# A change to a kernel

A Trainium2 kernel in Tile for eight cores. Each change is traced through the code before it is run; then its result is given, and at the end why.

## The inputs

From the reference program:

~~~python
D_MODEL = 1024
BATCH = 1
SEQ = 256
DEPTH = 1
N_META = 16
CONV_CH = D_MODEL
CONV_WIDTH = 31
RET_HEADS = 4
RET_DK = 256
RET_DV = 512
RET_CHUNK = 128
ROPE_BASE = 10000.0
COLS_CONV = 2 * CONV_CH
COLS_Q = RET_HEADS * RET_DK
COLS_K = RET_HEADS * RET_DK
COLS_V = RET_HEADS * RET_DV
COLS_G = RET_HEADS * RET_DV
COLS_GATE = 2 * D_MODEL
PROJ_COLS = COLS_CONV + COLS_Q + COLS_K + COLS_V + COLS_G + COLS_GATE
N_EXPERTS = 32
TOP_K = 4
D_EXPERT = D_MODEL
SWIGLU_LIMIT = 7.0
SWIGLU_ALPHA = 1.702
EXPERT_BLOCK = 128
EPS = 1e-5
kernel_name = "hybrid_conv_retention_moe_block"
_drawn_inputs = setup_float32
def setup_float32(seed: int = 0) -> dict:
    key = jax.random.key(0)
    ks = jax.random.split(key, 24)
    f32 = jnp.float32
    nrm = lambda k, shape, scale: jax.random.normal(k, shape, f32) * scale
    gain = lambda k, shape: 1.0 + 0.02 * jax.random.normal(k, shape, f32)
    return {
        "x": jax.random.normal(ks[0], (BATCH, SEQ, D_MODEL), f32),
        "meta_tokens": nrm(ks[1], (N_META, D_MODEL), 1.0),
        "norm_mix_w": gain(ks[2], (DEPTH, D_MODEL)),
        "w_in": nrm(ks[3], (DEPTH, D_MODEL, PROJ_COLS), D_MODEL ** -0.5),
        "conv_dw_w": nrm(ks[4], (DEPTH, CONV_WIDTH, CONV_CH), CONV_WIDTH ** -0.5),
        "conv_dw_b": nrm(ks[5], (DEPTH, CONV_CH), 0.02),
        "conv_ln_w": gain(ks[6], (DEPTH, CONV_CH)),
        "conv_ln_b": nrm(ks[7], (DEPTH, CONV_CH), 0.02),
        "w_conv_out": nrm(ks[8], (DEPTH, CONV_CH, D_MODEL), CONV_CH ** -0.5),
        "b_conv_out": nrm(ks[9], (DEPTH, D_MODEL), 0.02),
        "ret_gn_w": gain(ks[10], (DEPTH, RET_HEADS * RET_DV)),
        "w_ret_out": nrm(ks[11], (DEPTH, RET_HEADS * RET_DV, D_MODEL), (RET_HEADS * RET_DV) ** -0.5),
        "w_mix_out": nrm(ks[12], (DEPTH, D_MODEL, D_MODEL), D_MODEL ** -0.5),
        "norm_ffn_w": gain(ks[13], (DEPTH, D_MODEL)),
        "w_router": nrm(ks[14], (DEPTH, D_MODEL, N_EXPERTS), D_MODEL ** -0.5),
        "b_router": nrm(ks[15], (DEPTH, N_EXPERTS), 0.01),
        "w_gate_up": nrm(ks[16], (DEPTH, N_EXPERTS, D_MODEL, 2 * D_EXPERT), D_MODEL ** -0.5),
        "b_gate_up": nrm(ks[17], (DEPTH, N_EXPERTS, 2 * D_EXPERT), 0.02),
        "w_down": nrm(ks[18], (DEPTH, N_EXPERTS, D_EXPERT, D_MODEL), D_EXPERT ** -0.5),
        "b_down": nrm(ks[19], (DEPTH, N_EXPERTS, D_MODEL), 0.02),
        "norm_final_w": gain(ks[20], (D_MODEL,)),
    }
def setup_float32(seed=0):
    import zlib
    import numpy as np
    out = dict(_drawn_inputs(seed))
    spreads = {}
    factors = {'b_gate_up': 5.497, 'b_down': 6.367, 'norm_final_w': 2.958}
    for name, (base, spread) in spreads.items():
        noise = np.random.default_rng([zlib.crc32(name.encode()), seed]).standard_normal(out[name].shape)
        drawn = base * np.exp(spread * noise) if base else spread * noise
        out[name] = __import__('jax').numpy.asarray(drawn.astype(out[name].dtype))
    for name, factor in factors.items():
        out[name] = (out[name] * factor).astype(out[name].dtype)
    return out
def setup_inputs():
    return {k: jnp.asarray(v).astype(jnp.bfloat16) for k, v in setup_float32(0).items()}
~~~

## The kernel

This version passes the check below.

~~~python
import numpy as np
import concourse.bass as bass
from concourse import mybir
BF = mybir.dt.bfloat16
F16 = mybir.dt.float16
F32 = mybir.dt.float32
ALU = mybir.AluOpType
ACTF = mybir.ActivationFunctionType
ALL = ("core_a", "core_b", "hbm")
GROUPS = [list(range(8))]
EPS = 1e-5
CAP = 64
RING_A = 23
RING_B = 10
AHEAD = 700000
def input_shard_spec():
    return {
        "conv_dw_w": (None, None, ALL),
        "conv_dw_b": (None, ALL),
        "conv_ln_w": (None, ALL),
        "conv_ln_b": (None, ALL),
        "w_conv_out": (None, None, ALL),
        "b_conv_out": (None, ALL),
        "ret_gn_w": (None, ALL),
        "w_ret_out": (None, ALL, None),
        "w_mix_out": (None, ALL, None),
        "w_gate_up": (None, ALL, None, None),
        "b_gate_up": (None, ALL, None),
        "w_down": (None, ALL, None, None),
        "b_down": (None, ALL, None),
    }
def _tables():
    m = np.arange(128)
    ident = np.eye(128)
    tri = (m[:, None] < m[None, :]).astype(np.float64)
    iota = np.broadcast_to(np.arange(1, CAP + 1, dtype=np.float64), (128, CAP))
    mod16 = (m[:, None] % 16 == np.arange(16)[None, :]).astype(np.float64)
    half = (m[:, None] // 64 == np.arange(2)[None, :]).astype(np.float64)
    pack = np.concatenate([ident, tri, iota, mod16, half], axis=1).astype(np.float16)
    inv = 10000.0 ** (-np.arange(0, 256, 2, dtype=np.float64) / 256)
    ang = inv[:, None] * np.arange(272, dtype=np.float64)[None, :]
    rot = np.concatenate([np.cos(ang), np.sin(ang)], axis=1).astype(np.float16)
    lg = np.log1p(-np.exp2(-5.0 - np.arange(4, dtype=np.float64)))
    d = np.arange(256)[None, :] - m[:, None]
    dec = np.concatenate([np.where(d >= 0, np.exp(g * np.maximum(d, 0)), 0.0) for g in lg]).astype(np.float16)
    d = 16 + np.arange(256)[None, :] - np.arange(16)[:, None]
    small = np.zeros((4, 16, 3, 256))
    for h in range(4):
        small[h, :, 0] = np.exp(lg[h] * d)
        for r in range(8):
            for s in range(2):
                if r // 2 == h:
                    small[h, 2 * r + s, 1, 128 * s:128 * s + 128] = 1.0 / 512
                small[h, 2 * r + s, 2, 128 * s:128 * s + 128] = 1.0 / 1024
    return pack, rot, dec, small.reshape(64, 768).astype(np.float16)
def kernel(tc, ins, outs):
    nc = tc.nc
    V, S, G, T = nc.vector, nc.scalar, nc.gpsimd, nc.tensor
    sync_dep = mybir.DependencyInfo(mybir.DependencyClass.Sync, mybir.DependencyReason.DATA)
    order_dep = mybir.DependencyInfo(mybir.DependencyClass.NoSync, mybir.DependencyReason.DATA)
    pack_np, rot_np, dec_np, small_np = _tables()
    c_pack = nc.inline_tensor(pack_np, name="c_pack_tab")
    c_rot = nc.inline_tensor(rot_np, name="c_rot_tab")
    c_dec = nc.inline_tensor(dec_np, name="c_dec_tab")
    c_small = nc.inline_tensor(small_np, name="c_small_tab")
    pid = nc.sync.partition_id()
    pid_v = nc.vector.partition_id()
    head = pid // 2
    w_in = ins["w_in"][0].rearrange("(k p) n -> p k n", p=128)
    wgu, wdn = ins["w_gate_up"], ins["w_down"]
    with (
        tc.sbuf_pool(name="ring", bufs=RING_A) as ring,
        tc.sbuf_pool(name="keep", bufs=1) as keep,
        tc.psum_pool(name="ps", bufs=8) as pp,
    ):
        def bank(dtype=F32, shape=None):
            return pp.tile(shape or [128, 512], dtype, name="b", tag="b")
        p_recv = keep.tile([128, 2, 1024], F16, name="p_recv")
        x_mine = keep.tile([128, 256], F16, name="x_mine")
        x_all = keep.tile([128, 2, 1024], F16, name="x_all")
        g_mine = keep.tile([32, 32], F32, name="g_mine")
        g_all = keep.tile([128, 2, 32], F32, name="g_all")
        q_recv = [keep.tile([128, 2, 512], F16, name=f"q_recv{h}") for h in range(2)]
        o_mine = keep.tile([128, 256], BF, name="o_mine")
        o_all = [keep.tile([128, 1024], BF, name=f"o_all{h}") for h in range(2)]
        h1 = keep.tile([128, 256], F32, name="h1")
        pack = keep.tile([128, 338], F16, name="pack")
        ident16 = pack[:, 0:128]
        tri16 = pack[:, 128:256]
        iota = pack[:, 256:320]
        mod16 = pack[:, 320:336]
        half16 = pack[:, 336:338]
        zed = keep.tile([128, 240], F16, name="zed")
        same32 = keep.tile([128, 128], F32, name="same32")
        id32 = keep.tile([128, 128], F32, name="id32")
        mix_pool = tc.sbuf_pool(name="mix", bufs=1)
        mx = mix_pool.__enter__()
        x_sb = mx.tile([128, 2, 1024], BF, name="x_sb")
        m_sb = mx.tile([16, 1024], BF, name="m_sb")
        diag = mx.tile([128, 31, 128], BF, name="diag")
        rot = mx.tile([128, 2, 272], F16, name="rot")
        hnT = mx.tile([128, 8, 272], F16, name="hnT")
        dec = mx.tile([128, 256], F16, name="dec")
        small = mx.tile([16, 3, 256], F16, name="small")
        decm = small[:, 0, :]
        selr = small[:, 1, :].rearrange("p (s m) -> p s m", s=2)
        selc = small[:, 2, :].rearrange("p (s m) -> p s m", s=2)
        kT = mx.tile([128, 2, 272], F16, name="kT")
        qT = mx.tile([128, 2, 256], F16, name="qT")
        str_send = mx.tile([2, 512], BF, name="str_send")
        str_recv = mx.tile([16, 2, 256], BF, name="str_recv")
        stc_send = mx.tile([2, 512], BF, name="stc_send")
        stc_recv = mx.tile([16, 2, 256], BF, name="stc_recv")
        yg_mine = mx.tile([128, 512], F16, name="yg_mine")
        yr_send = mx.tile([128, 8, 256], F16, name="yr_send")
        yr_recv = mx.tile([128, 8, 256], F16, name="yr_recv")
        u_mine = mx.tile([128, 256], F16, name="u_mine")
        u_all = mx.tile([128, 8, 256], F16, name="u_all")
        p_send = mx.tile([128, 2, 1024], F16, name="p_send")
        throttled = []
        def load(out, in_):
            d = nc.sync.dma_start(out=out, in_=in_)
            ahead = 0
            for earlier, size in reversed(throttled):
                if ahead >= AHEAD:
                    tc.add_manual_dep(d.ins, earlier.ins.name, sync_dep, reason="pace the loads")
                    break
                ahead += size
            n = 1
            for v in out.shape:
                n *= v
            throttled.append((d, 2 * n))
            return d
        chunks = [0]
        def chunk():
            n = chunks[0]
            chunks[0] += 1
            if n < RING_A + 8 or (n - RING_A - 8) % (RING_A + RING_B) >= RING_B:
                return ring.tile([128, 2048], BF, name="wc", tag="wc")
            return ring2.tile([128, 2048], BF, name="wd", tag="wd")
        def load_cols(first):
            c = chunk()
            cv = c[:].rearrange("p (k n) -> p k n", k=8)
            for h in range(2):
                load(cv[:, 4 * h:4 * h + 4, :], w_in[:, 4 * h:4 * h + 4, bass.ds(first, 256)])
            return cv
        def load_cols2(first, second):
            c = chunk()
            cv = c[:].rearrange("p (k n) -> p k n", k=8)
            load(cv[:, :, 0:128], w_in[:, :, bass.ds(first, 128)])
            load(cv[:, :, 128:256], w_in[:, :, bass.ds(second, 128)])
            return cv
        def load_expert(e):
            gu, dn = [], []
            vv = wgu[0, e].rearrange("(k p) n -> p k n", p=128)
            for k in range(8):
                c = chunk()
                for h in range(2):
                    load(c[:, 1024 * h:1024 * h + 1024], vv[:, k, 1024 * h:1024 * h + 1024])
                gu.append(c)
            if e == 3:
                vv = wdn[0, e].rearrange("(k p) (h n) -> h p k n", p=128, h=2)
                for h in range(2):
                    for k in range(0, 8, 4):
                        c = chunk()
                        cv = c[:].rearrange("p (k n) -> p k n", k=4)
                        for q in range(0, 4, 2):
                            load(cv[:, q:q + 2, :], vv[h, :, k + q:k + q + 2, :])
                        dn += [cv[:, q, :] for q in range(4)]
                return gu, dn
            vv = wdn[0, e].rearrange("(k p) n -> p k n", p=128)
            for k in range(4):
                c = chunk()
                for h in range(2):
                    load(c[:, 1024 * h:1024 * h + 1024], vv[:, 2 * k + h, :])
                    dn.append(c[:, 1024 * h:1024 * h + 1024])
            return gu, dn
        with tc.collective(
            replica_groups=GROUPS,
            shared_outs=[t[:] for t in (str_recv, stc_recv, yr_recv, u_all, p_recv, x_all, g_all, *q_recv, *o_all)],
            sems=11,
        ) as cc:
            S.dma_start(out=pack[:], in_=c_pack[:, :])
            S.preload_act_table_set("natural_log_exp_and_others")
            xv = ins["x"][0].rearrange("(j p) d -> p j d", p=128)
            load(x_sb[:, 0, :], xv[:, 0, :])
            load(x_sb[:, 1, :], xv[:, 1, :])
            load(m_sb[:], ins["meta_tokens"][:, :])
            vec = mx.tile([35, 128], BF, name="vec")
            vecn = mx.tile([8, 128], BF, name="vecn")
            vec2 = mx.tile([64, 128], BF, name="vec2")
            G.dma_start(out=vecn[:], in_=ins["norm_mix_w"][0].rearrange("(t p) -> t p", p=128))
            G.dma_start(out=vec[0:31, :], in_=ins["conv_dw_w"][0])
            G.dma_start(out=vec[31:32, :], in_=ins["conv_dw_b"][:, :])
            G.dma_start(out=vec[32:33, :], in_=ins["conv_ln_w"][:, :])
            G.dma_start(out=vec[33:34, :], in_=ins["conv_ln_b"][:, :])
            G.dma_start(out=vec[34:35, :], in_=ins["b_conv_out"][:, :])
            gnb = mx.tile([128, 2], BF, name="gnb")
            load(rot[:].rearrange("p a b -> p (a b)"), c_rot[:, :])
            wab_c = load_cols2(1024 + pid * 128, pid * 128)
            wk_c = load_cols(3072 + head * 256)
            wq_c = load_cols(2048 + head * 256)
            wv_c = load_cols(4096 + pid * 256)
            load(dec[:], c_dec[bass.ds(head * 128, 128), :])
            load(small[:].rearrange("p s m -> p (s m)"), c_small[bass.ds(head * 16, 16), :])
            wg_c = load_cols(6144 + pid * 256)
            wgt_c = load_cols2(8192 + pid * 128, 9216 + pid * 128)
            wro_c = chunk()
            wro = wro_c[:].rearrange("p (t n) -> p t n", t=2)
            wroi = ins["w_ret_out"][0].rearrange("(p t) n -> p t n", t=2)
            for h in range(2):
                load(wro[:, h], wroi[:, h])
            wcm_c = chunk()
            wco = wcm_c[:, 0:1024].rearrange("p (r n) -> p r n", r=8)
            load(wco, ins["w_conv_out"][0].rearrange("(r p) n -> p r n", p=128))
            wmx = wcm_c[:, 1024:2048]
            load(wmx, ins["w_mix_out"][0])
            x_own = keep.tile([128, 256], BF, name="x_own")
            xo = ins["x"][0].rearrange("(j s i) (q f) -> s j q i f", j=2, s=8, q=4)
            for j in range(2):
                load(x_own[64 * j:64 * j + 64, :], xo[bass.ds(pid, 1), j].rearrange("s q i f -> (s q) i f"))
            wffn = keep.tile([128, 256], BF, name="wffn")
            wfin = keep.tile([128, 256], BF, name="wfin")
            wr_bf = mx.tile([128, 8, 32], BF, name="wr_bf")
            br = mx.tile([32, 32], BF, name="br")
            bd = keep.tile([128, 512], BF, name="bd")
            def late_loads():
                G.dma_start(out=gnb[:], in_=ins["ret_gn_w"][0].rearrange("(p t) -> p t", t=2))
                G.dma_start(out=vec2[:], in_=ins["b_gate_up"][0].rearrange("e (t p) -> (e t) p", p=128))
                for dst, src in ((wffn, ins["norm_ffn_w"][0]), (wfin, ins["norm_final_w"])):
                    for j in range(2):
                        G.dma_start(out=dst[64 * j:64 * j + 64, :],
                                    in_=src.rearrange("(q f) -> q f", q=4).unsqueeze(1).to_broadcast([4, 16, 256]))
                G.dma_start(out=wr_bf[:], in_=ins["w_router"][0].rearrange("(k p) e -> p k e", p=128))
                G.dma_start(out=br[:], in_=ins["b_router"][:, :].to_broadcast([32, 32]))
                G.dma_start(out=bd[0:4, :], in_=ins["b_down"][0, :, 0:512])
                G.dma_start(out=bd[64:68, :], in_=ins["b_down"][0, :, 512:1024])
            ordered = tc.manual_schedule(engines={mybir.EngineType.PE, mybir.EngineType.Activation, mybir.EngineType.DVE, mybir.EngineType.Pool})
            ordered.__enter__()
            ones16 = keep.tile([128, 128], F16, name="ones16")
            V.memset(ones16[:], 1.0)
            onec = mx.tile([128, 2, 2], F16, name="onec")
            V.memset(onec[:], 0.0)
            for s in range(2):
                V.memset(onec[:, s, s:s + 1], 1.0)
            mhalf = keep.tile([128, 1], F32, name="mhalf")
            V.memset(mhalf[:], -0.5)
            identb = mx.tile([128, 128], BF, name="identb")
            V.tensor_copy(out=identb[:], in_=ident16)
            warm = bank()
            for _ in range(70):
                T.matmul(warm[:, 0:128], lhsT=ones16[:], rhs=ones16[:], start=True, stop=True)
            up = mx.tile([128, 286], F16, name="up")
            V.memset(up[:, 0:14], 0.0)
            def fill(n):
                f = bank()
                for _ in range(n):
                    T.matmul(f[:, 0:336], lhsT=ones16[:], rhs=pack[:, 0:336], start=True, stop=True)
            ss = mx.tile([128, 3], F32, name="ss")
            rs = mx.tile([128, 3], F32, name="rs")
            vt = keep.tile([128, 35], F32, name="vt")
            bgu = keep.tile([128, 64], F32, name="bgu")
            nmw = keep.tile([128, 8], F32, name="nmw")
            dwb, lnw, lnb, bco = (vt[:, 31 + i:32 + i] for i in range(4))
            srcs = [(x_sb[:, 0, :], 128, 16), (x_sb[:, 1, :], 128, 144), (m_sb[:], 16, 0)]
            xns, tps = [], []
            for t, (src, n, off) in enumerate(srcs):
                if t == 1:
                    V.scalar_tensor_tensor(p_send[0:n, 1, :], src, 1.0, src, ALU.mult, ALU.mult, accum_out=ss[0:n, t:t + 1])
                else:
                    S.activation(p_send[0:n, 0, :], src, ACTF.Square, accum_out=ss[0:n, t:t + 1])
                V.tensor_scalar(rs[0:n, t:t + 1], ss[0:n, t:t + 1], 1.0 / 1024, EPS, ALU.mult, ALU.add)
                G.tensor_tensor(rs[0:n, t:t + 1], rs[0:n, t:t + 1], mhalf[0:n, 0:1], ALU.pow)
            def scale(t):
                src, n, off = srcs[t]
                xn = mx.tile([128, 1024], F16, name="xn", tag="xn", bufs=3)
                V.tensor_scalar(xn[0:n, :], src, rs[0:n, t:t + 1], None, ALU.mult)
                xns.append(xn)
            def flip(t):
                src, n, off = srcs[t]
                tp = bank(F16, [128, 1024])
                tpv = tp[:, 0:8 * n].rearrange("p (k t) -> p k t", k=8)
                for k in range(8):
                    T.transpose(tpv[:, k, :], xns[t][0:n, 128 * k:128 * k + 128], ident16[0:n, 0:n])
                tps.append(tpv)
            def evac(t, kv):
                src, n, off = srcs[t]
                V.tensor_tensor(hnT[:, 0:kv, off:off + n], tps[t][:, 0:kv, :],
                                nmw[:, 0:kv].unsqueeze(2).to_broadcast([128, kv, n]), ALU.mult)
                for k in range(kv, 8):
                    S.activation(hnT[:, k, off:off + n], tps[t][:, k, :], ACTF.Copy, scale=nmw[:, k:k + 1])
            vps = bank(BF, [128, 1024])
            T.transpose(vps[:, 0:8], vecn[:], identb[0:8, 0:8])
            V.tensor_copy(out=nmw[:], in_=vps[:, 0:8])
            scale(0)
            flip(0)
            scale(1)
            flip(1)
            evac(0, 5)
            vps1 = bank(BF, [128, 1024])
            T.transpose(vps1[:, 0:35], vec[:], identb[0:35, 0:35])
            S.activation(vt[:], vps1[:, 0:35], ACTF.Copy)
            scale(2)
            flip(2)
            evac(1, 5)
            evac(2, 8)
            for lo in range(0, 31, 4):
                hi = min(lo + 4, 31)
                (G if lo < 24 else V).tensor_tensor(
                    diag[:, lo:hi, :],
                    identb[:].unsqueeze(1).to_broadcast([128, hi - lo, 128]),
                    vt[:, lo:hi].unsqueeze(2).to_broadcast([128, hi - lo, 128]),
                    ALU.mult,
                )
            late_loads()
            def proj(out, wcv, cols, t0, t1):
                for k in range(8):
                    T.matmul(out, lhsT=wcv[:, k, cols], rhs=hnT[:, k, t0:t1], start=k == 0, stop=k == 7)
            lo_c, hi_c = slice(0, 128), slice(128, 256)
            ev_c, od_c = slice(0, 256, 2), slice(1, 256, 2)
            def rotary(dst, z1, z2, t0, n):
                tmp = [mx.tile([128, 272], F32, name=f"rt{i}", tag="rtmp", bufs=4) for i in range(4)]
                c, s = rot[:, 0, t0:t0 + n], rot[:, 1, t0:t0 + n]
                V.tensor_tensor(tmp[0][:, 0:n], z1, c, ALU.mult)
                V.tensor_tensor(tmp[1][:, 0:n], z2, s, ALU.mult)
                V.tensor_tensor(tmp[2][:, 0:n], z2, c, ALU.mult)
                V.tensor_tensor(tmp[3][:, 0:n], z1, s, ALU.mult)
                V.tensor_tensor(dst[:, 0, 0:n], tmp[0][:, 0:n], tmp[1][:, 0:n], ALU.subtract)
                V.tensor_tensor(dst[:, 1, 0:n], tmp[2][:, 0:n], tmp[3][:, 0:n], ALU.add)
            def sigmoid(buf):
                S.activation(buf, buf, ACTF.Exp, scale=-1.0)
                S.activation(buf, buf, ACTF.Ln, bias=1.0)
                S.activation(buf, buf, ACTF.Exp, scale=-1.0)
            def stats(parts, send, recv, sem):
                stp = bank()
                for i, (s, r) in enumerate(parts):
                    T.matmul(stp[0:2, 0:256], lhsT=onec[:, s, :], rhs=r, start=i == 0, stop=i == len(parts) - 1)
                V.tensor_copy(out=send[:, 0:256], in_=stp[0:2, 0:256])
                V.tensor_tensor(send[:, 256:512], stp[0:2, 0:256], send[:, 0:256], ALU.subtract)
                cc.remote_dma_broadcast_einops(recv[:].rearrange("p h n -> p (h n)"), send[:], remote_sem=sem,
                                               repeat="R s f -> S (R s) f")
                cc.wait_inc(sem, 16, acquire=[recv[:]])
            def norm_stats(recv, selm):
                bp = bank()
                for s in range(2):
                    for hl in range(2):
                        T.matmul(bp[:, 256 * s:256 * s + 256], lhsT=selm[:, s, :], rhs=recv[:, hl, :], start=hl == 0, stop=hl == 1)
                msq = mx.tile([128, 256], F32, name="msq", tag="msq", bufs=2)
                S.activation(msq[:], bp[:, 0:256], ACTF.Square)
                var = mx.tile([128, 256], F32, name="var", tag="var", bufs=2)
                V.scalar_tensor_tensor(var[:], bp[:, 256:512], EPS, msq[:], ALU.add, ALU.subtract)
                S.activation(var[:], var[:], ACTF.Ln)
                rstd = mx.tile([128, 256], F32, name="rstd", tag="rstd", bufs=2)
                S.activation(rstd[:], var[:], ACTF.Exp, scale=-0.5)
                return bp, rstd
            za, zb = bank(), bank()
            proj(zb[:, 0:272], wab_c, lo_c, 0, 272)
            proj(za[:, 0:272], wab_c, hi_c, 0, 272)
            sb_ = mx.tile([128, 272], F32, name="sb_")
            V.tensor_scalar(sb_[:], zb[:, 0:272], -40.0, None, ALU.max)
            sigmoid(sb_[:])
            V.tensor_tensor(up[:, 14:286], sb_[:], za[:, 0:272], ALU.mult)
            zk1, zk2 = bank(), bank()
            proj(zk1[:, 0:272], wk_c, lo_c, 0, 272)
            proj(zk2[:, 0:272], wk_c, hi_c, 0, 272)
            rotary(kT, zk1[:, 0:272], zk2[:, 0:272], 0, 272)
            cp = bank()
            for i in range(31):
                T.matmul(cp[:, 0:256], lhsT=diag[:, i, :], rhs=up[:, i:i + 256], start=i == 0, stop=i == 30)
            c16t = mx.tile([128, 256], F16, name="c16t")
            csq = mx.tile([128, 256], BF, name="csq")
            V.tensor_scalar(c16t[:], cp[:, 0:256], dwb, None, ALU.add)
            S.activation(csq[:], c16t[:], ACTF.Square)
            zq = bank()
            proj(zq[:, 0:256], wq_c, lo_c, 16, 272)
            proj(zq[:, 256:512], wq_c, hi_c, 16, 272)
            stats([(0, c16t[:]), (1, csq[:])], stc_send, stc_recv, cc.sems[1])
            rotary(qT, zq[:, 0:256], zq[:, 256:512], 16, 256)
            vT = mx.tile([128, 3, 256], F16, name="vT")
            vp, vp2 = bank(), bank()
            for o, t0, n in ((vp[:, 0:256], 16, 128), (vp[:, 256:512], 144, 128), (vp2[0:16, 0:256], 0, 16)):
                for k in range(8):
                    T.matmul(o, lhsT=hnT[:, k, t0:t0 + n], rhs=wv_c[:, k, :], start=k == 0, stop=k == 7)
            S.activation(vT[:, 0:2, :], vp[:].rearrange("p (t n) -> p t n", t=2), ACTF.Copy)
            S.activation(vT[0:16, 2, :], vp2[0:16, 0:256], ACTF.Copy)
            sT = mx.tile([128, 3, 256], F16, name="sT")
            sp1, sp2 = bank(), bank()
            for o, t0, n, q0 in ((sp1[:, 0:256], 16, 128, 0), (sp1[:, 256:384], 144, 128, 128), (sp2[0:16, 0:256], 0, 16, 0)):
                for d in range(2):
                    T.matmul(o, lhsT=kT[:, d, t0:t0 + n], rhs=qT[:, d, q0:256], start=d == 0, stop=d == 1)
            V.scalar_tensor_tensor(sT[:, 0, :], sp1[:, 0:256], 1.0 / 16, dec[:], ALU.mult, ALU.mult)
            V.scalar_tensor_tensor(sT[:, 1, 0:128], sp1[:, 256:384], 1.0 / 16, dec[:, 0:128], ALU.mult, ALU.mult)
            V.scalar_tensor_tensor(sT[0:16, 2, :], sp2[0:16, 0:256], 1.0 / 16, decm, ALU.mult, ALU.mult)
            zg = bank()
            proj(zg[:, 0:256], wg_c, ev_c, 16, 272)
            proj(zg[:, 256:512], wg_c, od_c, 16, 272)
            y16 = mx.tile([128, 512], F16, name="y16")
            ysq = mx.tile([128, 512], BF, name="ysq")
            yps = [bank(), bank()]
            for m in range(2):
                for t, n, q0 in ((0, 128, 0), (1, 128, 128), (2, 16, 0)):
                    T.matmul(yps[m][:, q0:256], lhsT=vT[0:n, t, m:256:2], rhs=sT[0:n, t, 0:256 - q0], start=t == 0, stop=t == 2,
                             skip_group_check=True)
                h = slice(256 * m, 256 * m + 256)
                V.tensor_copy(out=y16[:, h], in_=yps[m][:, 0:256])
                S.activation(ysq[:, h], y16[:, h], ACTF.Square)
            vps2 = bank(BF, [128, 1024])
            T.transpose(vps2[:, 0:64], vec2[:], identb[0:64, 0:64])
            zt = bank()
            proj(zt[:, 0:256], wgt_c, lo_c, 16, 272)
            stats([(0, y16[:, 0:256]), (0, y16[:, 256:512]), (1, ysq[:, 0:256]), (1, ysq[:, 256:512])],
                  str_send, str_recv, cc.sems[0])
            proj(zt[:, 256:512], wgt_c, hi_c, 16, 272)
            sg = mx.tile([128, 512], F32, name="sg")
            V.tensor_scalar(sg[:], zg[:], -40.0, None, ALU.max)
            bp, rstd = norm_stats(stc_recv, selc)
            cn = mx.tile([128, 256], F32, name="cn")
            V.tensor_tensor(cn[:], c16t[:], bp[:, 0:256], ALU.subtract)
            V.tensor_tensor(cn[:], cn[:], rstd[:], ALU.mult)
            sigmoid(sg[:])
            cl = mx.tile([128, 256], F32, name="cl")
            V.tensor_scalar(cl[:], cn[:], lnw, lnb, ALU.mult, ALU.add)
            ce = mx.tile([128, 256], F32, name="ce")
            V.tensor_scalar(ce[:], cl[:], -40.0, None, ALU.max)
            sigmoid(ce[:])
            gn = mx.tile([128, 2], F32, name="gn")
            V.tensor_copy(out=gn[:], in_=gnb[:])
            for m in range(2):
                h = slice(256 * m, 256 * m + 256)
                V.scalar_tensor_tensor(sg[:, h], sg[:, h], gn[:, m:m + 1], zg[:, h], ALU.mult, ALU.mult)
            V.tensor_tensor(u_mine[:], ce[:], cl[:], ALU.mult)
            cc.remote_dma_broadcast_einops(u_all[:], u_mine[:], remote_sem=cc.sems[3], repeat="R p f -> S p R f")
            cc.wait_inc(cc.sems[3], 16, acquire=[u_all[:]])
            tgt = mx.tile([128, 512], F32, name="tgt")
            bp, rstd = norm_stats(str_recv, selr)
            yn = mx.tile([128, 2, 256], F32, name="yn")
            V.tensor_tensor(yn[:], y16[:].rearrange("p (t n) -> p t n", t=2),
                            bp[:, 0:256].unsqueeze(1).to_broadcast([128, 2, 256]), ALU.subtract)
            V.tensor_tensor(yn[:].rearrange("p t n -> p (t n)"), yn[:].rearrange("p t n -> p (t n)"), sg[:], ALU.mult)
            V.tensor_tensor(yg_mine[:].rearrange("p (t n) -> p t n", t=2), yn[:],
                            rstd[:].unsqueeze(1).to_broadcast([128, 2, 256]), ALU.mult)
            S.activation(bgu[:], vps2[:, 0:64], ACTF.Copy)
            wr = mx.tile([128, 8, 32], F32, name="wr")
            G.tensor_copy(out=wr[:], in_=wr_bf[:])
            V.memset(zed[:], 0.0)
            V.tensor_copy(out=zed[:, 112:128], in_=mod16)
            G.tensor_copy(out=id32[:], in_=ident16)
            same_v = same32[:].rearrange("p (h q i) -> p h q i", h=2, q=4)
            for h in range(2):
                G.tensor_tensor(same_v[:, h], mod16.unsqueeze(1).to_broadcast([128, 4, 16]),
                                half16[:, h:h + 1].unsqueeze(2).to_broadcast([128, 4, 16]), ALU.mult)
            G.tensor_scalar(same32[:], same32[:], 1.0 / 1024, None, ALU.mult)
            bo, bo2 = bank(), bank()
            fill(10)
            for h in range(4):
                o = bank()
                for q in range(2):
                    col = 128 * (2 * h + q)
                    for t in range(2):
                        T.matmul(o[:, 256 * q:256 * q + 256], lhsT=wro[:, t, col:col + 128], rhs=yg_mine[:, 256 * t:256 * t + 256],
                                 start=t == 0, stop=t == 1)
                dst = yr_send[:, 2 * h:2 * h + 2, :].rearrange("p q n -> p (q n)")
                if h % 2:
                    S.activation(dst, o[:], ACTF.Copy)
                else:
                    V.tensor_copy(out=dst, in_=o[:])
            cc.remote_dma_broadcast_einops(yr_recv[:], yr_send[:], remote_sem=cc.sems[2], rearrange="R p S f -> S p R f")
            cc.wait_inc(cc.sems[2], 16, acquire=[yr_recv[:]])
            V.tensor_scalar(tgt[:], zt[:], -40.0, None, ALU.max)
            sigmoid(tgt[:])
            for r in range(8):
                T.matmul(bo2[:, 0:256], lhsT=wco[:, r, :], rhs=u_all[:, r, :], start=r == 0, stop=r == 7)
            fill(10)
            for r in range(8):
                T.matmul(bo[:, 0:256], lhsT=ident16, rhs=yr_recv[:, r, :], start=r == 0, stop=r == 7)
            m1 = mx.tile([128, 256], F32, name="m1")
            V.scalar_tensor_tensor(m1[:], bo2[:, 0:256], bco, tgt[:, 0:256], ALU.add, ALU.mult)
            m2 = mx.tile([128, 256], F32, name="m2")
            V.tensor_tensor(m2[:], tgt[:, 256:512], bo[:, 0:256], ALU.mult)
            mg = mx.tile([128, 256], F16, name="mg")
            V.tensor_tensor(mg[:], m1[:], m2[:], ALU.add)
            for j in range(2):
                for f in range(2):
                    o = bank()
                    T.matmul(o[:], lhsT=mg[:, 128 * j:128 * j + 128], rhs=wmx[:, 512 * f:512 * f + 512], start=True, stop=True)
                    if f:
                        S.activation(p_send[:, j, 512 * f:512 * f + 512], o[:], ACTF.Copy)
                    else:
                        V.tensor_copy(out=p_send[:, j, 512 * f:512 * f + 512], in_=o[:])
            cc.remote_dma_broadcast_einops(p_recv[:], p_send[:], remote_sem=cc.sems[4], rearrange="R (S i) j f -> S (R i) j f")
            cc.wait_inc(cc.sems[4], 16, acquire=[p_recv[:]])
            def reduce_rows(o, recv, width, offs, first, last):
                rf = recv[:].rearrange("p j f -> p (j f)")
                for i, c in enumerate(offs):
                    T.matmul(o, lhsT=zed[:, 112 - 16 * c:240 - 16 * c], rhs=rf[:, 256 * i:256 * i + 256],
                             start=first and i == 0, stop=last and i == len(offs) - 1)
            def inv_rms(pool, h):
                jk = pool.tile([128, 256], F16, name="jk")
                sq = pool.tile([128, 3], F32, name="sq")
                S.activation(jk[:], h, ACTF.Square, accum_out=sq[:, 0:1])
                o2 = bank()
                T.matmul(o2[:, 0:1], lhsT=same32[:], rhs=sq[:, 0:1], start=True, stop=True)
                V.tensor_scalar(sq[:, 1:2], o2[:, 0:1], EPS, None, ALU.add)
                G.tensor_tensor(sq[:, 2:3], sq[:, 1:2], mhalf[:], ALU.pow)
                return sq[:, 2:3]
            fill(14)
            o = bank()
            reduce_rows(o[:, 0:256], p_recv, 1024, range(8), True, True)
            V.tensor_tensor(h1[:], o[:, 0:256], x_own[:], ALU.add)
            r2 = inv_rms(mx, h1[:])
            hn2 = mx.tile([128, 256], F32, name="hn2")
            V.scalar_tensor_tensor(hn2[:], h1[:], r2, wffn[:], ALU.mult, ALU.mult)
            S.activation(x_mine[:], hn2[:], ACTF.Copy)
            cc.remote_dma_broadcast_einops(x_all[:].rearrange("p j f -> p (j f)"), x_mine[:], remote_sem=cc.sems[5],
                                           repeat="R (c i) f -> S (R i) (c f)", sizes={"i": 16})
            cc.wait_inc(cc.sems[5], 16, acquire=[x_all[:]])
            htp = bank()
            for h in range(2):
                T.transpose(htp[:, 128 * h:128 * h + 128], hn2[:, 128 * h:128 * h + 128], id32[:])
            h2T = mx.tile([128, 2, 4, 32], F32, name="h2T")
            for h in range(2):
                src = htp[:, 128 * h:128 * h + 128].rearrange("p (j q i) -> p q j i", j=2, q=4)
                V.tensor_copy(out=h2T[:, h].rearrange("p q (j i) -> p q j i", j=2), in_=src)
            lp = bank()
            for k in range(8):
                T.matmul(lp[0:32, 0:32], lhsT=h2T[:, k % 2, k // 2, :], rhs=wr[:, k, :], start=k == 0, stop=k == 7)
            fill(20)
            lo = mx.tile([32, 32], F32, name="lo")
            V.tensor_tensor(lo[:], lp[0:32, 0:32], br[:], ALU.add)
            t8 = mx.tile([32, 8], F32, name="t8")
            V.max(t8[:], lo[:])
            nm = mx.tile([32, 1], F32, name="nm")
            V.tensor_scalar(nm[:], t8[:, 0:1], -1.0, None, ALU.mult)
            ex = mx.tile([32, 32], F32, name="ex")
            S.activation(ex[:], lo[:], ACTF.Exp, bias=nm[:])
            V.memset(t8[:, 4:8], 3.0e38)
            lr = mx.tile([32, 32], F32, name="lr")
            V.match_replace(lr[:], t8[:], lo[:], -3.0e38)
            em = mx.tile([32, 32], F32, name="em")
            es = mx.tile([32, 2], F32, name="es")
            V.scalar_tensor_tensor(em[:], lr[:], -3.0e38, ex[:], ALU.is_equal, ALU.mult, accum_out=es[:, 0:1])
            V.reciprocal(es[:, 1:2], es[:, 0:1])
            V.tensor_scalar(g_mine[:], em[:], es[:, 1:2], None, ALU.mult)
            S.preload_act_table(ACTF.Tanh)
            cc.remote_dma_broadcast_einops(g_all[:], g_mine[:], remote_sem=cc.sems[6], repeat="R (j i) f -> S (R i) j f", sizes={"j": 2})
            cc.wait_inc(cc.sems[6], 16, acquire=[g_all[:]])
            ordered.__exit__(None, None, None)
            mix_pool.__exit__(None, None, None)
            with (
                tc.sbuf_pool(name="ring2", bufs=RING_B, reuse_waits="tile") as ring2,
                tc.sbuf_pool(name="moe", bufs=1, reuse_waits="tile") as mo,
            ):
                experts = [load_expert(e) for e in range(4)]
                g4 = mo.tile([128, 2, 4], F32, name="g4")
                V.tensor_copy(out=g4[:], in_=g_all[:, :, bass.ds(pid_v * 4, 4)])
                mk = mo.tile([128, 2, 4], F16, name="mk")
                V.tensor_scalar(mk[:], g4[:], 0.0, None, ALU.is_gt)
                pos = bank()
                T.matmul(pos[:, 0:4], lhsT=tri16, rhs=mk[:, 0, :], start=True, stop=True)
                T.matmul(pos[:, 4:8], lhsT=ones16[:], rhs=mk[:, 0, :], start=True, stop=False)
                T.matmul(pos[:, 4:8], lhsT=tri16, rhs=mk[:, 1, :], start=False, stop=True)
                posm = mo.tile([128, 2, 4], F32, name="posm")
                V.scalar_tensor_tensor(posm[:].rearrange("p j e -> p (j e)"), pos[:, 0:8], 1.0,
                                       mk[:].rearrange("p j e -> p (j e)"), ALU.add, ALU.mult)
                oh = mo.tile([128, 2, 4, CAP], F16, name="oh")
                V.tensor_tensor(oh[:].rearrange("p j e s -> p (j e) s"),
                                iota.unsqueeze(1).to_broadcast([128, 8, CAP]),
                                posm[:].rearrange("p j e -> p (j e)").unsqueeze(2).to_broadcast([128, 8, CAP]), ALU.is_equal)
                xg = mo.tile([128, 8, 4 * CAP], F16, name="xg")
                for kk in range(4):
                    o = bank()
                    for q in range(2):
                        k = 2 * kk + q
                        for j in range(2):
                            T.matmul(o[:, 256 * q:256 * q + 256], lhsT=x_all[:, j, 128 * k:128 * k + 128],
                                     rhs=oh[:, j, :, :].rearrange("p e s -> p (e s)"), start=j == 0, stop=j == 1)
                    dst = xg[:, 2 * kk:2 * kk + 2, :].rearrange("p q n -> p (q n)")
                    if kk % 2:
                        S.activation(dst, o[:], ACTF.Copy)
                    else:
                        V.tensor_copy(out=dst, in_=o[:])
                ohg = mo.tile([128, 2, 4, 2, CAP], F16, name="ohg")
                for dup in range(2):
                    G.tensor_tensor(ohg[:, :, :, dup, :].rearrange("p j e s -> p (j e) s"),
                                    oh[:].rearrange("p j e s -> p (j e) s"),
                                    g4[:].rearrange("p j e -> p (j e)").unsqueeze(2).to_broadcast([128, 8, CAP]), ALU.mult)
                gt = mo.tile([128, 4, 2, 128], F16, name="gt")
                g4h = mo.tile([128, 2, 128], F16, name="g4h")
                V.memset(g4h[:], 0.0)
                V.tensor_copy(out=g4h[:, :, 0:4], in_=g4[:])
                V.tensor_copy(out=g4h[:, :, 64:68], in_=g4[:])
                gb = mo.tile([128, 2, 128], F16, name="gb")
                def combine_weights():
                    gps = bank(F16, [128, 1024])
                    for e in range(4):
                        for j in range(2):
                            T.transpose(gps[:, 128 * (2 * e + j):128 * (2 * e + j) + 128],
                                        ohg[:, j, e, :, :].rearrange("p d s -> p (d s)"), ident16)
                    S.activation(gt[:].rearrange("p e j t -> p (e j t)"), gps[:], ACTF.Copy, scale=0.5)
                    bps = bank(F16, [128, 1024])
                    for j in range(2):
                        T.transpose(bps[:, 128 * j:128 * j + 128], g4h[:, j, :], ident16)
                    S.activation(gb[:].rearrange("p j t -> p (j t)"), bps[:, 0:256], ACTF.Copy)
                oo = {}
                def combine(e, ysb):
                    for j in range(2):
                        for dh in range(2):
                            r0 = 64 * dh
                            if e == 0:
                                oo[j, dh] = bank()
                                T.matmul(oo[j, dh][:], lhsT=gb[r0:r0 + 4, j, :], rhs=bd[r0:r0 + 4, :], start=True, stop=False)
                        for dh in range(2):
                            r0 = 64 * dh
                            T.matmul(oo[j, dh][:], lhsT=gt[r0:r0 + 64, e, j, :], rhs=ysb[r0:r0 + 64, :], start=False, stop=False)
                pending = []
                for e in range(4):
                    gu, dn = experts[e]
                    act = mo.tile([128, 8, CAP], F16, name="act", tag="act", bufs=2)
                    units = [bank(), bank()]
                    uv_ = [u[:].rearrange("p (c m s) -> p c m s", c=2, m=4) for u in units]
                    order = [(hh, k) for hh in range(2) for k in range(8)] if e < 3 else [(hh, k) for k in range(8) for hh in range(2)]
                    for hh, k in order:
                        for c in range(2):
                            for m in range(4):
                                col = 1024 * c + 128 * (4 * hh + m)
                                T.matmul(uv_[hh][:, c, m, :], lhsT=gu[k][:, col:col + 128], rhs=xg[:, k, CAP * e:CAP * e + CAP],
                                         start=k == 0 and c == 0 and m == 0, stop=k == 7, skip_group_check=True)
                    if e == 0:
                        combine_weights()
                    for hh in range(2):
                        ov = uv_[hh]
                        gb_, ub_ = (bgu[:, 16 * e + 8 * c + 4 * hh:16 * e + 8 * c + 4 * hh + 4].unsqueeze(2).to_broadcast([128, 4, CAP]) for c in range(2))
                        gv = mo.tile([128, 4, CAP], F32, name="gv", tag="gv", bufs=2)
                        uv = mo.tile([128, 4, CAP], F32, name="uv", tag="uv", bufs=2)
                        th = mo.tile([128, 4, CAP], F32, name="th", tag="th", bufs=2)
                        V.tensor_tensor(gv[:], ov[:, 0], gb_, ALU.add)
                        V.tensor_scalar(gv[:], gv[:], 7.0, None, ALU.min)
                        S.activation(th[:], gv[:], ACTF.Tanh, scale=0.851)
                        V.tensor_tensor(uv[:], ov[:, 1], ub_, ALU.add)
                        V.tensor_scalar(uv[:], uv[:], 7.0, -7.0, ALU.min, ALU.max)
                        V.scalar_tensor_tensor(uv[:], uv[:], 1.0, gv[:], ALU.add, ALU.mult)
                        V.scalar_tensor_tensor(act[:, 4 * hh:4 * hh + 4, :], th[:], 1.0, uv[:], ALU.add, ALU.mult)
                    if e == 3:
                        break
                    yo = bank()
                    for k in range(8):
                        for dh in range(2):
                            T.matmul(yo[64 * dh:64 * dh + 64, :], lhsT=act[:, k, :], rhs=dn[k][:, 512 * dh:512 * dh + 512],
                                     start=k == 0, stop=k == 7)
                    ysb = mo.tile([128, 512], F16, name="ysb", tag="ysb", bufs=4)
                    S.activation(ysb[:], yo[:], ACTF.Copy)
                    pending.append((e, ysb))
                    if e >= 2:
                        for it in pending:
                            combine(*it)
                last = tc.manual_schedule(engines={mybir.EngineType.PE, mybir.EngineType.Activation, mybir.EngineType.DVE})
                last.__enter__()
                fill(14)
                yos = {}
                def down(dh, ks):
                    if dh not in yos:
                        yos[dh] = bank()
                    for k in ks:
                        r0 = 64 * (k % 2)
                        T.matmul(yos[dh][r0:r0 + 64, :], lhsT=act[:, k, :], rhs=dn[8 * dh + k], start=k < 2, stop=k > 5)
                def finish(dh):
                    ysb = mo.tile([128, 512], F16, name="ysb", tag="ysb", bufs=4)
                    V.tensor_copy(out=ysb[:, 0:256], in_=yos[dh][:, 0:256])
                    S.activation(ysb[:, 256:512], yos[dh][:, 256:512], ACTF.Copy)
                    op = mo.tile([128, 2, 512], F16, name="op", tag="op", bufs=2)
                    for j in range(2):
                        T.matmul(oo[j, dh][:], lhsT=gt[:, 3, j, :], rhs=ysb[:], start=False, stop=True)
                        if j:
                            S.activation(op[:, j, :], oo[j, dh][:], ACTF.Copy)
                        else:
                            V.tensor_copy(out=op[:, j, :], in_=oo[j, dh][:])
                    cc.remote_dma_broadcast_einops(q_recv[dh][:], op[:], remote_sem=cc.sems[7 + dh], rearrange="R (S i) j f -> S (R i) j f")
                    cc.wait_inc(cc.sems[7 + dh], 16, acquire=[q_recv[dh][:]])
                down(0, range(8))
                down(1, range(4))
                finish(0)
                down(1, range(4, 8))
                finish(1)
                o = bank()
                T.matmul(o[:, 0:256], lhsT=id32[:], rhs=h1[:], start=True, stop=False)
                for dh in range(2):
                    fill(5)
                    reduce_rows(o[:, 0:256], q_recv[dh], 512, [2 * dh, 2 * dh + 1, 2 * dh + 4, 2 * dh + 5], False, dh == 1)
                r3 = inv_rms(mo, o[:, 0:256])
                V.scalar_tensor_tensor(o_mine[:], o[:, 0:256], r3, wfin[:], ALU.mult, ALU.mult)
                for j in range(2):
                    cc.remote_dma_broadcast_einops(o_all[j][:], o_mine[64 * j:64 * j + 64, :], remote_sem=cc.sems[9 + j],
                                                   repeat="R (c i) f -> S (R i) (c f)", sizes={"i": 16})
                for j in range(2):
                    cc.wait_inc(cc.sems[9 + j], 16, acquire=[o_all[j][:]])
                    nc.sync.dma_start(out=outs[0][0, 128 * j:128 * j + 128, :], in_=o_all[j][:])
                last.__exit__(None, None, None)
~~~

## The check

Each version is built for the chip and then run in the instruction-level simulator with its race detector on. The run must end, and the outputs must be finite and agree with the reference within bounds. A version can fail by a data race, a semaphore race, a deadlock, NaN or inf, wrong values, a read of memory that it has not written, or a refusal by the build. The simulator fills memory that was never written with NaN and refuses most reads of bytes that still belong to an earlier tile. Tile gives a tile its slot at its first write; tiles of one tag take their slots in the order in which the code first writes them, while other ready work may be reordered; a deadlock over slots is found when the kernel is built. The race detector takes semaphore waits and drains, with what follows from them, as order. Queue order serves between TensorE's matmuls and transposes, except in the row-tile case below; on another engine it does not order a compute instruction's write after an earlier compute instruction's read, whatever the distance. It also counts as data races, when nothing orders them, two engines on one PSUM bank and 32-partition quadrant, reads included; two matmuls from different row tiles of one tiling mode into one bank and quadrant; and two Pool instructions in which different Q7 cores both read or both write the same 16 partitions, the cores being counted from each operand's start partition. A wait on an engine's compute instruction covers its earlier compute instructions. Most reads of SBUF or PSUM bytes last written under another tensor's name are refused, padding included.

## Change 1, to the kernel above

~~~diff
--- before.py
+++ after.py
@@ -10,6 +10,7 @@
 GROUPS = [list(range(8))]
 EPS = 1e-5
 CAP = 64
+SHIFT = 0
 RING_A = 23
 RING_B = 10
 AHEAD = 700000
@@ -559,13 +560,20 @@
                 T.matmul(pos[:, 0:4], lhsT=tri16, rhs=mk[:, 0, :], start=True, stop=True)
                 T.matmul(pos[:, 4:8], lhsT=ones16[:], rhs=mk[:, 0, :], start=True, stop=False)
                 T.matmul(pos[:, 4:8], lhsT=tri16, rhs=mk[:, 1, :], start=False, stop=True)
+                for j in range(2):
+                    T.matmul(pos[0:1, 8:12], lhsT=ones16[:, 0:1], rhs=mk[:, j, :], start=j == 0, stop=j == 1)
                 posm = mo.tile([128, 2, 4], F32, name="posm")
-                V.scalar_tensor_tensor(posm[:].rearrange("p j e -> p (j e)"), pos[:, 0:8], 1.0,
+                V.scalar_tensor_tensor(posm[:].rearrange("p j e -> p (j e)"), pos[:, 0:8], 1.0 + SHIFT,
                                        mk[:].rearrange("p j e -> p (j e)"), ALU.add, ALU.mult)
                 oh = mo.tile([128, 2, 4, CAP], F16, name="oh")
                 V.tensor_tensor(oh[:].rearrange("p j e s -> p (j e) s"),
                                 iota.unsqueeze(1).to_broadcast([128, 8, CAP]),
                                 posm[:].rearrange("p j e -> p (j e)").unsqueeze(2).to_broadcast([128, 8, CAP]), ALU.is_equal)
+                over = mo.tile([1, 5], F32, name="over")
+                V.tensor_scalar(over[:, 0:4], pos[0:1, 8:12], CAP + 0.5 - SHIFT, None, ALU.is_gt)
+                V.tensor_reduce(over[:, 4:5], over[:, 0:4], mybir.AxisListType.X, ALU.max)
+                flags = mo.tile([1, 5], mybir.dt.int32, name="flags")
+                V.tensor_copy(out=flags[:], in_=over[:])
                 xg = mo.tile([128, 8, 4 * CAP], F16, name="xg")
                 for kk in range(4):
                     o = bank()
@@ -612,8 +620,76 @@
                         for dh in range(2):
                             r0 = 64 * dh
                             T.matmul(oo[j, dh][:], lhsT=gt[r0:r0 + 64, e, j, :], rhs=ysb[r0:r0 + 64, :], start=False, stop=False)
+                def overflow(e, spare, banks):
+                    c1, c2, c3, c4, w0, w1 = spare
+                    pa, pb, pc = banks
+                    f32 = c4[:].bitcast(F32)
+                    gv, uv, th, sh = f32[:, 0:192], f32[:, 192:384], f32[:, 384:576], f32[:, 576:578]
+                    c1v = c1[:].bitcast(F16)
+                    oh2 = c1v[:, 0:384].rearrange("p (j s) -> p j s", j=2)
+                    ohg2 = c1v[:, 384:768].rearrange("p (j s) -> p j s", j=2)
+                    gt2 = c1v[:, 768:1280].rearrange("p (b j t) -> p b j t", b=2, j=2)
+                    ysb2 = c1v[:, 1280:1792]
+                    xg2 = c2[:, 0:1536].bitcast(F16).rearrange("p (k s) -> p k s", k=8)
+                    act2 = c3[:, 0:1536].bitcast(F16).rearrange("p (k s) -> p k s", k=8)
+                    for b in range(3):
+                        V.tensor_scalar(sh, posm[:, :, e], -64.0 * (b + 1), None, ALU.add)
+                        for j in range(2):
+                            V.tensor_scalar(oh2[:, j, 64 * b:64 * b + 64], iota, sh[:, j:j + 1], None, ALU.is_equal)
+                    for j in range(2):
+                        V.tensor_scalar(ohg2[:, j, :], oh2[:, j, :], g4[:, j, e:e + 1], None, ALU.mult)
+                    for k in range(8):
+                        o = (pa, pb)[k % 2]
+                        for j in range(2):
+                            T.matmul(o[:, 0:192], lhsT=x_all[:, j, 128 * k:128 * k + 128], rhs=oh2[:, j, :], start=j == 0, stop=j == 1)
+                        V.tensor_copy(out=xg2[:, k, :], in_=o[:, 0:192])
+                    tp = pc[:].bitcast(F16)
+                    for b, n in ((0, 128), (1, 64)):
+                        for j in range(2):
+                            T.transpose(tp[0:n, 128 * (2 * b + j):128 * (2 * b + j) + 128], ohg2[:, j, 128 * b:128 * b + n], ident16)
+                        S.activation(gt2[0:n, b, :, :].rearrange("p j t -> p (j t)"), tp[0:n, 256 * b:256 * b + 256], ACTF.Copy, scale=0.5)
+                    guv = wgu[0, e].rearrange("(k p) n -> p k n", p=128)
+                    for m in range(8):
+                        c = (w0, w1)[m % 2]
+                        cv = c[:].rearrange("p (c k n) -> p c k n", c=2, k=8)
+                        o = (pa, pb)[m % 2]
+                        for h in range(2):
+                            G.dma_start(out=cv[:, h], in_=guv[:, :, 1024 * h + 128 * m:1024 * h + 128 * m + 128])
+                            for k in range(8):
+                                T.matmul(o[:, 256 * h:256 * h + 192], lhsT=cv[:, h, k, :], rhs=xg2[:, k, :], start=k == 0, stop=k == 7)
+                        V.tensor_scalar(gv, o[:, 0:192], bgu[:, 16 * e + m:16 * e + m + 1], 7.0, ALU.add, ALU.min)
+                        S.activation(th, gv, ACTF.Tanh, scale=0.851)
+                        V.tensor_scalar(uv, o[:, 256:448], bgu[:, 16 * e + 8 + m:16 * e + 9 + m], 7.0, ALU.add, ALU.min)
+                        V.tensor_scalar(uv, uv, -7.0, 1.0, ALU.max, ALU.add)
+                        V.tensor_tensor(uv, uv, gv, ALU.mult)
+                        V.scalar_tensor_tensor(act2[:, m, :], th, 1.0, uv, ALU.add, ALU.mult)
+                    dnv = wdn[0, e].rearrange("(k p) n -> p k n", p=128)
+                    for dh in range(2):
+                        for b, n in ((0, 128), (1, 64)):
+                            yo = (pa, pb)[b]
+                            for q in range(2):
+                                c = (w0, w1)[q]
+                                cv = c[:].rearrange("p (k n) -> p k n", k=4)
+                                G.dma_start(out=cv, in_=dnv[:, 4 * q:4 * q + 4, 512 * dh:512 * dh + 512])
+                                for k in range(4):
+                                    T.matmul(yo[0:n, :], lhsT=act2[:, 4 * q + k, 128 * b:128 * b + n], rhs=cv[:, k, :],
+                                             start=q == 0 and k == 0, stop=q == 1 and k == 3)
+                            S.activation(ysb2[0:n, :], yo[0:n, :], ACTF.Copy)
+                            for j in range(2):
+                                T.matmul(oo[j, dh][:], lhsT=gt2[0:n, b, j, :], rhs=ysb2[0:n, :], start=False, stop=False)
+                workers = (nc.tensor, nc.scalar, nc.vector, nc.gpsimd)
+                def flag(i):
+                    return {w.engine: w.value_load(flags[0:1, i:i + 1], min_val=0, max_val=1) for w in workers}
                 pending = []
                 for e in range(4):
+                    if e == 3:
+                        spare, banks = [chunk() for _ in range(6)], [bank() for _ in range(3)]
+                        for arm in tc.Switch(flag(4), 2):
+                            if arm:
+                                for oe in range(4):
+                                    for inner in tc.Switch(flag(oe), 2):
+                                        if inner:
+                                            overflow(oe, spare, banks)
                     gu, dn = experts[e]
                     act = mo.tile([128, 8, CAP], F16, name="act", tag="act", bufs=2)
                     units = [bank(), bank()]
~~~

### Trace

1. Hunks in order.
- `SHIFT = 0`: a constant used twice.
- Two M=1 matmuls into `pos[0:1, 8:12]`, in the `pos` bank. The posm scalar becomes `1.0 + SHIFT` = 1.0.
- New `mo` tiles `over` [1,5] F32 and `flags` [1,5] int32, with three DVE ops.
- `overflow(e, spare, banks)`: a fallback over six ring chunks and three PSUM banks, adding into `oo`.
- `workers`/`flag`: `value_load` on PE, ACT, DVE and Pool.
- At e == 3: six `chunk()` calls, three `bank()` calls, and an outer `tc.Switch` with four inner ones.

2. The count matmuls. `lhsT=ones16[:, 0:1]` is [128,1] and `rhs=mk[:, j, :]` is [128,4], so the output is [1,4], matching `pos[0:1, 8:12]`. j=0 has start and j=1 has stop. Does that start damage columns 0:8? The Trainium skill's PSUM page says `first_mm` clears bits over the bank and the quadrants written, not data. The group in 4:8 has already had its `stop=True`, so no later accumulation needs those bits. All these matmuls are on TensorE with K=128, so no row tiles differ, and DVE reads of the bank are serialised against PE by Tile. The values are token counts per expert.

3. The flag arithmetic. `over[:, 0:4]` is count > 64.5. `over[:, 4:5]` is their max. `flags` copies all five, so every byte read by `flags[0:1, i:i+1]`, i = 0..4, was written under that name. DVE may read PSUM, and fp32 to int32 of 0.0 or 1.0 is exact. The same-engine read-after-write on `over` goes through one tile, so Tile places the wait. The argument order of `tensor_reduce` cannot be settled from the printed lines; nothing shown contradicts it.

4. Do the flags come out 0 here? 256 tokens times top 4 over 32 experts is 32 on average, and the passing code drops any token past slot 64 (iota ends at 64). Because it agrees with the reference, an overflow is unlikely, though not excluded. Either arm should therefore be right; both are built.

5. Ring slots for `spare`. The mixing part uses chunks n = 0..7: `wab_c`, `wk_c`, `wq_c`, `wv_c`, `wg_c`, `wgt_c`, `wro_c`, `wcm_c`. The experts use 12 each, n = 8..55. n < 31 goes to `ring`; 31..40 go to `ring2`; 41..55 go to `ring`. That makes 31 + 15 = 46 ring tiles over 23 slots. Spare n = 56..61 gives (n-31)%33 = 25..30, at least 10, so all go to `ring`. Tiles n=41..55 take the slots of n=8..22 (expert 0 and three chunks of expert 1). The spares take slots from n=23..30, which are expert 1's remaining ring chunks. Their readers end in iteration 1.
Can this cycle? The first writes of the spares are at e == 3, after all expert loads in code order, and the slots they need depend only on expert 1's matmuls. Eight slots come free and six are wanted. There is no cycle.

6. PSUM banks. At e == 2 `combine` takes four `oo` banks. Expert 2's units and `yo` have had their last reads by then. The three `banks` make seven of eight. Units of expert 3 come later in code order and take the eighth and then a released one; the last use of `banks` is inside the Switch, before them. `finish` and `fill` see the same pressure as before.

7. Accumulating into `oo` from the arm. `combine` with dh=1 uses `gt[64:128]`, K=64 at row 64; `overflow` with b=1 uses `gt2[0:64]`, K=64 at row 0, into the same `oo[j, 1]`. Are these two row tiles of one mode unordered? The overflow matmul reads `ysb2`, which ACT writes after waiting on `yo` matmuls issued after `combine`. The PE to ACT to PE chain covers the earlier PE matmuls, so they are ordered. Between two overflow experts the b=1 row tile is 0 every time.

8. Arm indices. b = 0, 1, 2 subtract 64, 128, 192 from posm, so slots 65..256 map to 1..64 in three blocks; unselected tokens have posm 0 and match nothing. c1: 384 + 384 + 512 + 512 = 1792 of 2048 F16. c2 and c3: 8×192 = 1536. c4: 578 of 1024 F32. Weight views: 2×8×128 = 2048 and 4×512 = 2048. Transposes of F16 into `pc` bitcast to F16 write [128,128] then [64,128] at columns 0, 128, 256, 384, matching the ACT read of 256·b. First trip m=0: gate columns 0..127, up columns 1024..1151, bias `bgu[:, 16e]` and `16e+8`. Last m=7: 896..1023 and 1920..2047, bias 16e+7 and 16e+15, as the main path has them. The 0.5 factor is in `gt2`; `bd` was already added for every token through `gb`.

9. Operand legality in the arm. In `overflow` Pool only issues DMAs of BF to BF from HBM into SBUF and touches no PSUM. Each DVE op has at most one PSUM input; the pointer scalars start at partition 0. BF weights against F16 moving data are the types the main expert loop has. ACT writes F16 to SBUF only. No output exceeds a bank: 256 + 192 = 448 and 512 columns. Legal as far as the printed lines go.

10. `w0`/`w1` are reloaded by Pool DMA each m or q while PE reads the previous contents. Within one tile Tile tracks write-after-read, so the reload waits for the matmuls of two trips earlier.

11. The skipped path. SP is not among `workers`; does an arm need it? All instructions in the arm are on PE, ACT, DVE and Pool, including `G.dma_start`, so SP executes nothing there. The spares' slot waits lie in a block that may not run, and later waits on ticks raised in an arm must be made good in the other. That is the builder's work for `tc.Switch`, whose code is not printed. The `cc` operations and `last` schedule stay outside the Switch. No remote semaphore is touched by an arm.

12. Space. `over` and `flags` add 20 bytes each before padding. Ring 94208 + ring2 40960 + keep about 24.2 KB + moe about 27.2 KB is near 186.7 KB, against roughly 208 KiB usable, so the growth does not matter.

13. Weighing. No certain fault was found. The riskiest new access is the spares' reuse of ring slots inside a conditional; it is closed by `chunk()` placing n = 56..61 on slots whose last readers are expert 1's matmuls, and by all expert loads preceding the Switch in code. What remains uncertain is the builder's handling of a Switch inside the collective, where a hang or a refusal would show first. The forecast is a pass, with the overflow arm probably not taken.

Verdict before the run: it passes the check (chance of passing: 71 in 100).

### Result

The version passed the check.

## Why change 1 passed

A near version deadlocked:

~~~text
concourse.bass_interp.DeadlockException: Deadlock detected!
Tile wc_1649 (needed by I-1611, BassTileSwitchBlock from kernel.py::686) is waiting for a slot of tag 'wc' (without tag= or offset=, a tile's tag is its name) of pool 'ring' (bufs=23); only 12 of that tag's slots are held (by wc_942, wc_945, wc_948, wc_951, wc_954, wc_957, wc_960, wc_963, wc_966, wc_969, wc_972, wc_975), but this control-flow block can't start until as many are free as its body uses.
If the tiles on a line above must be live at the same time, raise bufs= for their tag or give some of them another tag.
[cut]
~~~

From that version to this one (the hunks that bear on the fault; one other is left out):

~~~diff
--- before.py
+++ after.py
@@ -621,6 +621,9 @@
                             r0 = 64 * dh
                             T.matmul(oo[j, dh][:], lhsT=gt[r0:r0 + 64, e, j, :], rhs=ysb[r0:r0 + 64, :], start=False, stop=False)
-                def overflow(e):
-                    c1 = chunk()
+                def overflow(e, spare, banks):
+                    c1, c2, c3, c4, w0, w1 = spare
+                    pa, pb, pc = banks
+                    f32 = c4[:].bitcast(F32)
+                    gv, uv, th, sh = f32[:, 0:192], f32[:, 192:384], f32[:, 384:576], f32[:, 576:578]
                     c1v = c1[:].bitcast(F16)
                     oh2 = c1v[:, 0:384].rearrange("p (j s) -> p j s", j=2)
@@ -628,10 +631,8 @@
                     gt2 = c1v[:, 768:1280].rearrange("p (b j t) -> p b j t", b=2, j=2)
                     ysb2 = c1v[:, 1280:1792]
-                    c2, c3 = chunk(), chunk()
                     xg2 = c2[:, 0:1536].bitcast(F16).rearrange("p (k s) -> p k s", k=8)
                     act2 = c3[:, 0:1536].bitcast(F16).rearrange("p (k s) -> p k s", k=8)
                     for b in range(3):
-                        sh = mo.tile([128, 2], F32, name="sh", tag="sh", bufs=2)
-                        V.tensor_scalar(sh[:], posm[:, :, e], -64.0 * (b + 1), None, ALU.add)
+                        V.tensor_scalar(sh, posm[:, :, e], -64.0 * (b + 1), None, ALU.add)
                         for j in range(2):
                             V.tensor_scalar(oh2[:, j, 64 * b:64 * b + 64], iota, sh[:, j:j + 1], None, ALU.is_equal)
@@ -650,12 +651,11 @@
                     guv = wgu[0, e].rearrange("(k p) n -> p k n", p=128)
                     for m in range(8):
-                        c = chunk()
+                        c = (w0, w1)[m % 2]
                         cv = c[:].rearrange("p (c k n) -> p c k n", c=2, k=8)
-                        o = bank()
+                        o = (pa, pb)[m % 2]
                         for h in range(2):
                             G.dma_start(out=cv[:, h], in_=guv[:, :, 1024 * h + 128 * m:1024 * h + 128 * m + 128])
                             for k in range(8):
                                 T.matmul(o[:, 256 * h:256 * h + 192], lhsT=cv[:, h, k, :], rhs=xg2[:, k, :], start=k == 0, stop=k == 7)
-                        gv, uv, th = (mo.tile([128, 4, CAP], F32, name=n, tag=n, bufs=2)[:].rearrange("p a b -> p (a b)")[:, 0:192] for n in ("gv", "uv", "th"))
                         V.tensor_scalar(gv, o[:, 0:192], bgu[:, 16 * e + m:16 * e + m + 1], 7.0, ALU.add, ALU.min)
                         S.activation(th, gv, ACTF.Tanh, scale=0.851)
@@ -667,7 +667,7 @@
                     for dh in range(2):
                         for b, n in ((0, 128), (1, 64)):
-                            yo = bank()
+                            yo = (pa, pb)[b]
                             for q in range(2):
-                                c = chunk()
+                                c = (w0, w1)[q]
                                 cv = c[:].rearrange("p (k n) -> p k n", k=4)
                                 G.dma_start(out=cv, in_=dnv[:, 4 * q:4 * q + 4, 512 * dh:512 * dh + 512])
@@ -684,4 +684,5 @@
                 for e in range(4):
                     if e == 3:
+                        spare, banks = [chunk() for _ in range(6)], [bank() for _ in range(3)]
                         for arm in tc.Switch(flag(4), 2):
                             if arm:
@@ -689,5 +690,5 @@
                                     for inner in tc.Switch(flag(oe), 2):
                                         if inner:
-                                            overflow(oe)
+                                            overflow(oe, spare, banks)
                     gu, dn = experts[e]
                     act = mo.tile([128, 8, CAP], F16, name="act", tag="act", bufs=2)
~~~

The change holds because the four calls of `overflow` share six chunks and three banks instead of each taking their own. The place most likely to break is slot supply for the outer `tc.Switch`. The near version's message states the rule: the control-flow block "can't start until as many are free as its body uses", and it names a `wc` tile.

There, `overflow(e)` called `chunk()` itself: 1 + 2 + 8 + 8 = 19 times, so 76 for four experts. Counting on from n = 56, 54 of those have tag `wc`. Twelve `wc` slots were held, likely expert 3's twelve chunks, n = 44..55, which all lie in `ring` and are read only after the Switch. That leaves 23 - 12 = 11 free. The holders wait behind the block and the block waits for more slots than are free, so the build finds a deadlock.

Here `spare, banks = [chunk() for _ in range(6)], [bank() for _ in range(3)]` makes one set. The `tile()` calls stand outside the Switch, but the slots are still taken at the first writes, inside it; what falls is the number of tiles the body uses. Every expert writes into it through `c1, c2, c3, c4, w0, w1 = spare` and `c = (w0, w1)[m % 2]`. All six are `wc` (n = 56..61), and 6 fits in 11. With four `oo` banks held, the three `banks` also fit in eight.

On a chip. No chip run of this version is shown, and a pass in the simulator leaves that open.

The trace in hindsight. The forecast was right. Step 5 decided it: six spares, all in `ring`, after every expert load. It did not use the rule that a block waits for its whole body's slots. By the Switch eleven slots are free: its eight (n = 23..30) plus n = 41..43.

False: step 9, "ACT writes F16"; `th` is F32, a slice of `c4[:].bitcast(F32)`.

Step 3's `tensor_reduce` argument order and step 11's handling of `tc.Switch` rested on unseen code; the pass shows that this build accepts both. Whether the overflow arm ran is not shown, so the pass does not show that its values are right.

To carry over. When tiles are used inside a Switch whose later code still holds slots of the same tag, count every tile that the whole body uses and that does not already hold a slot against the slots free before the block, and let its arms share one set of tiles if the count does not fit.
